# A change to a kernel

A Trainium2 kernel in Tile. Each change is traced through the code before it is run; then its result is given, and at the end why.

## The inputs

From the reference program:

~~~python
D_MODEL = 1024
BATCH = 1
SEQ = 1024
DEPTH = 2
GRID_W = 64
CTX_LEN = 256
HEAD_DIM = 64
ROPE_THETA = 10000.0
EPS = 1e-6
Q_BLOCK = 128
NEG_INF = -1e30
ATTN_SCALE = HEAD_DIM ** -0.5
A_HEADS = 8
A_KV_HEADS = 2
B_HEADS = 8
B_KV_HEADS = 2
B_WINDOW = 128
C_WIDTH = 512
C_CONV = 31
D_HEADS = 8
NA_KH = 8
NA_KW = 16
A_Q = A_HEADS * HEAD_DIM
A_KV = A_KV_HEADS * HEAD_DIM
B_Q = B_HEADS * HEAD_DIM
B_KV = B_KV_HEADS * HEAD_DIM
D_W = D_HEADS * HEAD_DIM
EVEN_WIDTHS = (A_Q, A_KV, A_KV, A_Q, B_Q, B_KV, B_KV, B_Q)
ODD_WIDTHS = (C_WIDTH, C_WIDTH, C_WIDTH, D_W, D_W, D_W, D_W)
EVEN_IN = sum(EVEN_WIDTHS)
ODD_IN = sum(ODD_WIDTHS)
EVEN_MIX = A_Q + B_Q
ODD_MIX = C_WIDTH + D_W
kernel_name = "hybrid_dit_ctx_prefix_attn_conv_natten"
_drawn_inputs = setup_inputs
def setup_inputs(seed: int = 0) -> dict:
    key = jax.random.key(seed)
    ks = jax.random.split(key, 24)
    n_even = (DEPTH + 1) // 2
    n_odd = DEPTH // 2
    f32 = jnp.float32
    def nrm(k, shape, scale):
        return jax.random.normal(k, shape, f32) * scale
    return {
        "x": nrm(ks[0], (BATCH, SEQ, D_MODEL), 1.0),
        "c": nrm(ks[1], (BATCH, D_MODEL), 1.0),
        "ctx": nrm(ks[2], (BATCH, CTX_LEN, D_MODEL), 1.0),
        "c_ctx": nrm(ks[3], (D_MODEL,), 1.0),
        "mod_w": nrm(ks[4], (DEPTH, D_MODEL, 3 * D_MODEL), 0.5 * D_MODEL ** -0.5),
        "mod_b": nrm(ks[5], (DEPTH, 3 * D_MODEL), 0.02),
        "norm_g": 1.0 + nrm(ks[6], (DEPTH, D_MODEL), 0.05),
        "ev_w_in": nrm(ks[7], (n_even, D_MODEL, EVEN_IN), D_MODEL ** -0.5),
        "ev_w_out": nrm(ks[8], (n_even, EVEN_MIX, D_MODEL), EVEN_MIX ** -0.5),
        "a_q_gain": 1.0 + nrm(ks[9], (n_even, HEAD_DIM), 0.05),
        "a_k_gain": 1.0 + nrm(ks[10], (n_even, HEAD_DIM), 0.05),
        "b_sink": nrm(ks[11], (n_even, B_HEADS), 0.5),
        "od_w_in": nrm(ks[12], (n_odd, D_MODEL, ODD_IN), D_MODEL ** -0.5),
        "od_w_out": nrm(ks[13], (n_odd, ODD_MIX, D_MODEL), ODD_MIX ** -0.5),
        "c_dw_w": nrm(ks[14], (n_odd, C_CONV, C_WIDTH), C_CONV ** -0.5),
        "c_dw_b": nrm(ks[15], (n_odd, C_WIDTH), 0.02),
        "c_ln_g": 1.0 + nrm(ks[16], (n_odd, C_WIDTH), 0.05),
        "c_ln_b": nrm(ks[17], (n_odd, C_WIDTH), 0.02),
        "d_rpb": nrm(ks[18], (n_odd, D_HEADS, 2 * NA_KH - 1, 2 * NA_KW - 1), 0.1),
        "final_g": 1.0 + nrm(ks[19], (D_MODEL,), 0.05),
    }
def setup_inputs(seed=0):
    import zlib
    import numpy as np
    out = dict(_drawn_inputs(seed))
    spreads = {}
    factors = {'ctx': 3.721,
     'mod_b': 5.993,
     'norm_g': 7.612,
     'a_q_gain': 8.0,
     'a_k_gain': 8.0,
     'b_sink': 8.0,
     'c_dw_b': 38.571,
     'c_ln_g': 23.102,
     'c_ln_b': 59.881,
     'd_rpb': 21.711}
    for name, (base, spread) in spreads.items():
        noise = np.random.default_rng([zlib.crc32(name.encode()), seed]).standard_normal(out[name].shape)
        drawn = base * np.exp(spread * noise) if base else spread * noise
        out[name] = __import__('jax').numpy.asarray(drawn.astype(out[name].dtype))
    for name, factor in factors.items():
        out[name] = (out[name] * factor).astype(out[name].dtype)
    return out
~~~

## The kernel

This version passes the check below. Parts that the changes do not touch are left out, as marked.

~~~python
import numpy as np
from contextlib import ExitStack
from itertools import chain
import concourse.bass as bass
import concourse.tile as tile
from concourse import mybir
from concourse._compat import with_exitstack
from concourse.masks import make_identity
F32 = mybir.dt.float32
F32R = mybir.dt.float32r
ALU = mybir.AluOpType
AF = mybir.ActivationFunctionType
# ... lines 13 to 15 left out
P = 128
DK = 8
# ... lines 18 to 20 left out
EPS = 1e-6
SCALE = 0.125
NEG = -1.0e30
CHUNKS = ((0, 256), (256, 512), (768, 512))
NA_LO = (0, 0, 0, 0, 2, 3, 4, 5)
# ... lines 26 to 32 stand in the diff
ORDER = (2, 3, 0, 1)
QORD = (2, 3, 4, 0, 5, 6, 1, 7, 8, 9)
class Group:
    def __init__(self, **k):
        self.__dict__.update(k)
@with_exitstack
def tile_kernel(ctx: ExitStack, tc: tile.TileContext, a, out):
    nc = tc.nc
    VE, SC, GP, PE, SY = nc.vector, nc.scalar, nc.gpsimd, nc.tensor, nc.sync
    cp = ctx.enter_context(tc.tile_pool(name="cp", bufs=1, reuse_waits="tile"))
    bigp = ctx.enter_context(tc.tile_pool(name="bigp", bufs=5))
    dp = ctx.enter_context(tc.tile_pool(name="dp", bufs=1, space=DRAM))
    ps = ctx.enter_context(tc.tile_pool(name="ps", bufs=2, space=PSUM))
# ... lines 46 to 52 stand in the diff
            tag = ("pp", "mx")[turn[0] // 2 % 2]
        return ps.tile([P, 512], F32, tag=tag, name=name, bufs=BUFS[tag])
    uid = [0]
    def nm(s):
        uid[0] += 1
        return f"{s}_{uid[0]}"
    def dram(name, shape, dt=F32):
        return dp.tile(shape, dt, tag=name, name=name)
    def const(name, shape, eng=SY, pool=None):
        t = (pool or cp).tile(shape, F32, tag=name, name=name)
        eng.dma_start(t, a[name])
        return t
    cc = const("cc", [P, DK, 2])
# ... lines 66 to 77 left out
    SC.activation(cth, cc, AF.Tanh, scale=0.5)
    VE.scalar_tensor_tensor(cth, cth, 1.0, cc, op0=ALU.add, op1=ALU.mult)
    VE.tensor_scalar(csil, cth, 0.5, None, op0=ALU.mult)
    csr = cp.tile([P, DK, 4], F32R, tag="csr", name="csr")
    VE.tensor_copy(csr[:, :, 0:2], csil)
    VE.tensor_tensor(csr[:, :, 2:4], csil, csr[:, :, 0:2].bitcast(F32), op=ALU.subtract)
    modT = [cp.tile([P, 24, 2], F32, tag=f"modT{l}", name=f"modT{l}") for l in range(2)]
    gs = [cp.tile([P, DK, 2], F32, tag=f"gs{l}", name=f"gs{l}") for l in range(2)]
    def mod_half(pool, l, part, j):
        pb = bank("pp", nm("pm"))
        c0 = part * 1024 + j * 512
        for d2 in range(4):
            k = (part * 8 + j * 4 + d2) % 3
            w = kvp.tile([P, NTOK], F32, tag=("KA", "KB", "VH")[k], name=nm("mw"))
# ... lines 92 to 97 left out
        SC.copy(row, pb[0:2, :])
# ... lines 99 to 103 left out
        dst = modT[l][:, o : o + 4, :]
        VE.tensor_tensor(dst, trv, modb[:, l, o : o + 4, None].broadcast_to([P, 4, 2]), op=ALU.add)
        if part == 1:
            VE.scalar_tensor_tensor(gs[l][:, j * 4 : j * 4 + 4, :], dst, 1.0,
                                    normg[:, l, j * 4 : j * 4 + 4, None].broadcast_to([P, 4, 2]),
                                    op0=ALU.add, op1=ALU.mult)
    def mod_half_v(pool, l, part, j, conds):
        c0 = part * 1024 + j * 512
        accs = [pool.tile([P, 512], F32, tag="macc", name=nm("macc"), bufs=2) for _ in conds]
        pre = []
        for dk in range(DK):
            if solo[0] and dk % 2 == 0:
                mk[0] = (mk[0] + 1) % 3
                w2 = kvp.tile([P, NTOK], F32, tag=("KA", "KB", "VH")[mk[0]], name=nm("mw"))[:, 0:1024]
                w2 = w2.rearrange("p (d n) -> p d n", d=2)
                SY.dma_start(w2, a["mod_w"][l, dk * P : (dk + 2) * P, c0 : c0 + 512].rearrange("(d p) n -> p d n", d=2))
# ... lines 120 to 125 stand in the diff
            for q, t in zip(conds, accs):
                if dk == 0:
                    VE.tensor_scalar(t, w, csil[:, dk, q : q + 1], None, op0=ALU.mult)
                else:
                    VE.scalar_tensor_tensor(t, w, csil[:, dk, q : q + 1], t, op0=ALU.mult, op1=ALU.add)
# ... lines 131 to 133 left out
        for n_, (q, t) in enumerate(zip(conds, accs)):
            if solo[0]:
                th = kvp.tile([P, 512], F32R, tag="QH", name=nm("mh"), bufs=3)
                tl = kvp.tile([P, 512], F32R, tag="QL", name=nm("ml"), bufs=3)
            else:
                th = a0.tile([P, 512], F32R, tag="ph", name=nm("mh"), bufs=LOOK0 + 1)
                tl = a0.tile([P, 512], F32R, tag="pl", name=nm("ml"), bufs=LOOK0 + 1)
            split(t, th, tl, "s", "g")
# ... lines 142 to 146 left out
            VE.tensor_tensor(modT[l][:, o : o + 4, q], tr[:, n_ * 8 : n_ * 8 + 8].rearrange("p (i c) -> p i c", c=2)[:, :, 0],
                             modb[:, l, o : o + 4], op=ALU.add)
            if part == 1:
                js = slice(j * 4, j * 4 + 4)
                VE.scalar_tensor_tensor(gs[l][:, js, q], modT[l][:, o : o + 4, q], 1.0, normg[:, l, js],
                                        op0=ALU.add, op1=ALU.mult)
        yield
    def newton_rsqrt(pool, v, n, tag):
        r = pool.tile([P, 16], F32, tag=tag + "r", name=nm("nr"), bufs=2)
        t = pool.tile([P, 16], F32, tag=tag + "t", name=nm("nt"), bufs=2)
        GP.tensor_tensor(r[:, :n], v, mhalf[:, :n], op=ALU.pow)
        VE.tensor_tensor(t[:, :n], r[:, :n], v, op=ALU.mult)
        VE.tensor_tensor(t[:, :n], t[:, :n], r[:, :n], op=ALU.mult)
# ... lines 160 to 162 left out
    def rstd_steps(pool, accs, n, tag, inv=1.0):
        nb = n // P
        tr = bank("tr", nm("trs"))
        for b in range(nb):
            for k, acc in enumerate(accs):
                PE.matmul(tr[:, 2 * b : 2 * b + 2], acc[:, b * P : (b + 1) * P], ones, start=(k == 0),
                          stop=(k == len(accs) - 1))
        v = pool.tile([P, 8], F32, tag="rbv", name=nm("rbv"), bufs=2)
        VE.tensor_scalar(v[:, :nb], tr[:, 0 : 2 * nb].rearrange("p (b two) -> p b two", two=2)[:, :, 0],
                         inv, EPS, op0=ALU.mult, op1=ALU.add)
        r = newton_rsqrt(pool, v[:, :nb], nb, "rb")
        yield
        yield
        bc = bank(tag, nm("bc"))
        for b in range(nb):
            PE.matmul(bc[:, b * P : (b + 1) * P], r[:, b : b + 1].broadcast_to([P, P]), ident, start=True, stop=True)
        return bc
    def run(gen):
        while True:
            try:
                next(gen)
            except StopIteration as e:
                return e.value
# ... lines 186 to 192 left out
    def Hs(h, part, tok, n, dk):
        c = 0 if tok < 256 else (1 if tok < 768 else 2)
        o = tok - CHUNKS[c][0]
        return h[c][part][:, dk, o : o + n]
    def split(src, hi, lo, heng="s", leng="g"):
        if heng == "s":
            SC.copy(hi, src)
        else:
            VE.tensor_copy(hi, src)
        (GP if leng == "g" else VE).tensor_tensor(lo, src, hi.bitcast(F32), op=ALU.subtract)
    def make_h(l, c, xs, bc, h):
        cond = 1 if c == 0 else 0
# ... lines 205 to 212 stand in the diff
        PE.matmul(o, ll, rh, start=False, stop=last)
    def load_w(pool, src, c0, nco, width, bufs, leng=lambda dk: "g", dks=range(DK), rb=3):
        wh, wl = {}, {}
        for dk in dks:
            raw = pool.tile([P, width], F32, tag="wr", name=nm("wr"), bufs=rb)
            SY.dma_start(raw[:, :nco], src[dk * P : (dk + 1) * P, c0 : c0 + nco])
            h = pool.tile([P, width], F32R, tag="wh", name=nm("wh"), bufs=bufs)
            lo = pool.tile([P, width], F32R, tag="wl", name=nm("wl"), bufs=bufs)
            split(raw[:, :nco], h[:, :nco], lo[:, :nco], "s", leng(dk))
            wh[dk] = h
            wl[dk] = lo
        return wh, wl
    def silu2(psrc, dst):
        SC.activation(dst, psrc, AF.Tanh, scale=0.5)
        VE.scalar_tensor_tensor(dst, dst, 1.0, psrc, op0=ALU.add, op1=ALU.mult)
    kvp = ctx.enter_context(tc.tile_pool(name="kvp", bufs=1, reuse_waits="tile"))
    bd = const("k_bd", [12, 512], SC, kvp)
    Ks, Vs = [], []
    def kv_tiles():
        v_tiles(kvp.tile([P, 10, P], F32R, tag="VH", name="VHt"), kvp.tile([P, 10, 64], F32R, tag="VL", name="VLt"))
        k_tiles(kvp)
    def v_tiles(VH, VL):
        GP.memset(VH[:, :, 64:128].bitcast(F32), 1.0)
        Vs.append((VH, VL))
    def k_tiles(pool):
        KA = pool.tile([P, NTOK], F32R, tag="KA", name=nm("KAt"))
        KB = pool.tile([P, NTOK], F32R, tag="KB", name=nm("KBt"))
        GP.memset(KB[64:68, :].bitcast(F32), 1.0)
# ... lines 241 to 250 left out
    def attn_prep(pool, g):
        QH = pool.tile([P, 512], F32R, tag="QH", name=nm("QH"), bufs=3)
        QL = pool.tile([P, 512], F32R, tag="QL", name=nm("QL"), bufs=3)
        g.QH, g.QL = QH, QL
        g.load_q(QH, QL)
        for _ in range(4):
            yield
        mp = pool.tile([P, 4, 4], F32, tag="mp", name=nm("mp"), bufs=2)
        yield from g.maxes(QH, mp)
        nr = 12 if g.sink is not None else 4
# ... lines 261 to 263 left out
        if g.sink is not None:
            sk1, sk8 = g.sink
            VE.tensor_tensor(m8, m8, sk8, op=ALU.max)
        VE.tensor_scalar(nmt[:, 0:4], m8, -1.0, None, op0=ALU.mult)
        if g.sink is not None:
            se = pool.tile([P, 4], F32, tag="se", name=nm("se"), bufs=2)
            VE.scalar_tensor_tensor(se, nmt[:, 0:4].bitcast(F32), SCALE, sk1, op0=ALU.mult, op1=ALU.add)
            SC.activation(se, se, AF.Exp)
            VE.tensor_copy(nmt[:, 4:8], se)
            VE.tensor_tensor(nmt[:, 8:12], se, nmt[:, 4:8].bitcast(F32), op=ALU.subtract)
        for _ in range(3):
            yield
        tr2 = bank("tr", nm("trn"))
        PE.transpose(tr2[0:nr, 0:P], nmt[:, 0:nr].bitcast(F32), ident)
        VE.tensor_tensor(QL[64 : 64 + nr, :].rearrange("p (h q) -> p h q", h=4),
                         tr2[0:nr, None, 0:P].broadcast_to([nr, 4, P]),
                         bd[0:nr, :].rearrange("p (h q) -> p h q", h=4), op=ALU.mult)
    def attn_gen(pool, groups, vshare, look, nexts=None):
        preps = [g.prep for g in groups]
        items = [(g, t) for g in groups for t in range(len(g.tiles))]
        pend = []
        cnt = [0]
        def flush():
            g, t, ph, pl = pend.pop(0)
            k, q0, n, _ = g.tiles[t]
            if t == 0:
                g.ov = bank("ov", nm("ov"))
                if g.load_v is not None:
# ... lines 292 to 297 left out
            PE.matmul(o, VH[:, k, :], pl[:, :n], start=False, stop=(last and g.sink is None))
            if last:
                if g.sink is not None:
                    PE.matmul(g.ov, g.skm(), g.QL[0:76, :], start=False, stop=True)
                r1 = pool.tile([P, 8, 32], F32, tag="r1", name=nm("r1"), bufs=1)
                r8 = pool.tile([P, 8], F32, tag="r8", name=nm("r8"), bufs=2)
                rb = pool.tile([P, 256], F32, tag="rb", name=nm("rb"), bufs=1)
# ... lines 305 to 308 left out
                VE.transpose(rb, r8[:, :, None].broadcast_to([P, 8, 32]))
                g.finish(g.ov, rb)
        for p in preps[:2]:
            for n_, _ in enumerate(p):
                if n_ % 2:
                    yield
        for gi, g in enumerate(groups):
# ... lines 316 to 320 left out
        for g, t in items:
# ... lines 322 to 325 left out
            st = bank("st", nm("st"))
# ... lines 327 to 353 left out
    def weave(main, nmain, fill, nfill, last=True):
        done = 0
        for k in range(nmain):
            next(main, None)
            while done * nmain < (k + 1) * nfill:
                next(fill, None)
                done += 1
        for _ in fill:
            pass
        if last:
            for _ in main:
                pass
# ... lines 366 to 376 left out
    a0 = a0x.enter_context(tc.tile_pool(name="a0", bufs=1, reuse_waits="tile"))
    sink = const("sink", [P, 8], SC, kvp)
    sink8 = kvp.tile([P, 8], F32, tag="sink8", name="sink8")
    VE.tensor_scalar(sink8, sink, 8.0, None, op0=ALU.mult)
    def load_kd(u):
        load_k(u, Kd[u][:, 0, :], Kd[u][:, 1, :])
    def group0(u, qb):
        isb = u >= 2
        def load_q(QH, QL):
            src = Qd[u][qb].rearrange("(e d) s a t -> d s e (a t)", e=2)
# ... lines 387 to 439 left out
        def finish(ov, rb):
            y = a0.tile([P, 2, P], F32, tag="y", name=nm("y"), bufs=1)
            for e in range(2):
                es = slice(e * 64, (e + 1) * 64)
                VE.tensor_tensor(y[es], den(ov[0:64, :], e), rb[es, :].rearrange("p (a q) -> p a q", a=2),
                                 op=ALU.mult)
            VE.scalar_tensor_tensor(y, y, 0.5, g.gt, op0=ALU.mult, op1=ALU.mult)
            fs, ts = slice(2 * u, 2 * u + 2), slice(qb * P, (qb + 1) * P)
            if u != ORDER[-1]:
                st_ = a0.tile([P, 2, 2, P], F32R, tag="ost", name=nm("ost"), bufs=2)
                split(y, st_[:, 0], st_[:, 1], "s", "v")
                for s_ in range(2):
                    SY.dma_start(Od[:, s_, fs, ts], st_[:, s_].bitcast(F32))
            else:
                c = 0 if qb < 2 else (1 if qb < 6 else 2)
                o = qb * P - CHUNKS[c][0]
                split(y, oh[c][0][:, fs, o : o + P], oh[c][1][:, fs, o : o + P], "s", "v")
# ... lines 457 to 460 left out
        g.prep = attn_prep(kvp, g)
        return g
    def attn0(u):
        load_kd(u)
        yield from attn_gen(a0, [group0(u, qb) for qb in QORD], 6, LOOK0)
    NSTEP = ((16, 168), (12, 84))
    with ExitStack() as p0x:
        w0p = p0x.enter_context(tc.tile_pool(name="w0p", bufs=1, reuse_waits="tile"))
        W0B = 8
        def load_w0(src, u, n):
            return load_w(w0p, a[src], u * n, n, 384, W0B, rb=2)
        with tc.tile_pool(name="st0", bufs=1, reuse_waits="tile") as st0:
            for c in range(3):
                h[c] = new_h(c)
            xraw = {}
            def load_x(c):
                t0, n = CHUNKS[c]
                if c == 2:
                    tags = ["pf"] * 2 + ["ph"] * 3 + ["pl"] * 3
                    xraw[c] = [a0.tile([P, n], F32, tag=t, name=nm("xr2"), bufs=2 if t == "pf" else LOOK0 + 1) for t in tags]
                else:
                    t = st0.tile([P, DK, n], F32, tag=f"xr{c}", name=f"xr{c}")
                    xraw[c] = [t[:, dk, :] for dk in range(DK)]
                    for d in range(0, DK, 4):
                        (SC, SY)[XQ].dma_start(t[:, d : d + 4, :],
                                     a["cT"][:, d : d + 4, :] if c == 0 else a["xT"][:, d : d + 4, 0:n])
                    return
                for dk in range(DK):
                    SC.dma_start(xraw[c][dk], a["xT"][:, dk, t0 - 256 : t0 - 256 + n])
            def norm_x(c):
                n = CHUNKS[c][1]
                acc = kvp.tile([P, 512], F32, tag="QH", name=nm("acc"), bufs=3)
                for dk in range(DK):
                    if dk == 0:
                        SC.activation(acc[:, :n], xraw[c][0], AF.Square)
                    else:
                        sq = kvp.tile([P, 512], F32, tag="QL", name=nm("sq"), bufs=3)
                        SC.activation(sq[:, :n], xraw[c][dk], AF.Square)
                        VE.tensor_tensor(acc[:, :n], acc[:, :n], sq[:, :n], op=ALU.add)
                return acc
            def norm_bc(c, acc):
                n = CHUNKS[c][1]
                return run(rstd_steps(st0, [acc], n, "st"))[:, :n]
            accs, bcs, mh = [], [], [(0, 0), (0, 1), (1, 0), (1, 1)]
            for ev in PLAN:
                if ev in "01":
                    load_x(int(ev))
                elif ev == "p":
                    SC.dma_start(modb, a["mod_b"])
                    SC.dma_start(normg, a["norm_g"])
                elif ev == "n":
                    accs.append(norm_x(len(accs)))
                elif ev == "w":
                    w0 = load_w0("ev_qkv", ORDER[0], 384)
                elif ev == "m":
                    mod_half(st0, 0, *mh.pop(0))
                elif ev == "b":
                    bcs.append(norm_bc(len(bcs), accs[len(bcs)]))
            load_x(2)
            for c in range(3):
                if c == 2:
                    bcs.append(norm_bc(2, norm_x(2)))
                make_h(0, c, lambda dk, c=c: xraw[c][dk], bcs[c], h[c])
        ap = p0x.enter_context(tc.tile_pool(name="p0", bufs=1, reuse_waits="tile"))
        kcs = const("k_cs", [P, 2, 8, 64], SY, ap)
        gain = const("gain", [P, 320], SY, ap)
        bmask = const("k_bm", [P, 384], SY, a0)
        bmt = a0.tile([P, 2, P], F32R, tag="bmt", name="bmt")
        sk = a0.tile([76, P], F32R, tag="sk", name="sk")
        identr = a0.tile([P, P], F32R, tag="identr", name="identr")
        cst = a0.tile([P, 512], F32, tag="pf", name="cst", bufs=2)
        SY.dma_start(cst[:, 0:256], a["k_bt"].rearrange("p a b -> p (a b)"))
        SY.dma_start(cst[0:76, 256:384], a["k_sk"])
        VE.tensor_copy(bmt, cst[:, 0:256].rearrange("p (a b) -> p a b", a=2))
        VE.tensor_copy(sk, cst[0:76, 256:384])
        VE.tensor_copy(identr, ident)
        tails = []
        beat = [0]
        mark = [None]
# ... lines 540 to 546 stand in the diff
                        next(mods, None)
        gw = {}
        def load_g0(u):
            wh, wl = {}, {}
            for d2 in range(4):
                h_ = a0.tile([P, 2, 256], F32R, tag="ph", name=nm("gh"), bufs=LOOK0 + 1)
                l_ = a0.tile([P, 2, 256], F32R, tag="pl", name=nm("gl"), bufs=LOOK0 + 1)
                raw = a0.tile([P, 2, 256], F32, tag="pf", name=nm("gr"), bufs=2)
                SY.dma_start(raw, a["ev_g"][2 * d2 * P : (2 * d2 + 2) * P, u * 256 : (u + 1) * 256]
                             .rearrange("(d p) n -> p d n", d=2))
                split(raw, h_, l_)
# ... lines 558 to 568 stand in the diff
                    mm3(pp[:, :n], wh[dk][:, ms_], wl[dk][:, ms_], Hs(h, 0, t0, n, dk), Hs(h, 1, t0, n, dk),
                        dk == 0, dk == DK - 1)
                    if dk % 3 == 1:
                        tick()
                        yield
                sg = ap.tile([P, 640], F32, tag="rt2", name=nm("sg"), bufs=2)
                silu2(pp[:, :n], sg[:, :n])
                mark[0] = SY.dma_start(Gs[u][:, m, t0 : t0 + n], sg[:, :n])
                for _ in range(2):
                    if tails:
                        qk_tail(*tails.pop(0))
        def proj_qkv(u, w):
            wh, wl = w or load_w0("ev_qkv", u, 384)
            for jp in range(5):
                pc = ap.tile([P, 2, 384], F32, tag="pc", name=nm("pc"), bufs=3)
                for jj in range(2):
                    j = 2 * jp + jj
                    pp = bank("pp", nm("pq"))
                    for dk in range(DK):
                        mm3(pp[:, :384], Hs(h, 0, j * P, P, dk), Hs(h, 1, j * P, P, dk), wh[dk], wl[dk],
                            dk == 0, dk == DK - 1)
                        if dk % 3 == 1:
                            tick()
                            yield
                    SC.copy(pc[:, jj, :], pp[:, 0:384])
                    if len(tails) > 2:
                        qk_tail(*tails.pop(0))
                p5 = pc[:, :, 0:320].rearrange("p j (h d) -> p j h d", d=64)
                t2 = ap.tile([P, 2, 5, 64], F32, tag="rt2", name=nm("rt2"), bufs=2)
                if u < 2:
                    SC.activation(t2, p5, AF.Square)
                    ss = ap.tile([P, 16], F32, tag="ss", name=nm("ss"), bufs=2)
                    s10 = ss[:, 0:10].rearrange("p (j h) -> p j h", j=2)
                    VE.tensor_reduce(s10, t2, axis=AX.X, op=ALU.add)
                    VE.tensor_scalar(ss[:, 0:10], ss[:, 0:10], 1.0 / 64.0, EPS, op0=ALU.mult, op1=ALU.add)
                    r = newton_rsqrt(ap, ss[:, 0:10], 10, "sr")
                    for i in range(10):
                        q5 = p5[:, i // 5, i % 5, :]
                        VE.scalar_tensor_tensor(q5, q5, r[:, i : i + 1], gain[:, i % 5 * 64 : (i % 5 + 1) * 64],
                                                op0=ALU.mult, op1=ALU.mult)
                vs = ap.tile([P, 2, 2, 64], F32R, tag="vs", name=nm("vs"), bufs=2)
                SC.copy(vs[:, 0], pc[:, :, 320:384])
                GP.tensor_tensor(vs[:, 1], pc[:, :, 320:384], vs[:, 0].bitcast(F32), op=ALU.subtract)
                SY.dma_start(Vd[u][:, :, 2 * jp : 2 * jp + 2], vs.bitcast(F32))
                if jp > 0:
                    s4 = p5.rearrange("p j h (i two) -> p j h i two", two=2)
                    d4 = t2.rearrange("p j h (i two) -> p j h i two", two=2)
                    k4 = kcs[:, 1, 2 * jp - 2 : 2 * jp, :].rearrange("p j (i two) -> p j i two", two=2)
                    for e in range(2):
                        for jj in range(2):
                            VE.tensor_tensor(d4[:, jj, :, :, e], s4[:, jj, :, :, 1 - e],
                                             k4[:, jj, None, :, e].broadcast_to([P, 5, 32]), op=ALU.mult)
                    VE.tensor_tensor(p5, p5, kcs[:, 0, 2 * jp - 2 : 2 * jp, None, :].broadcast_to([P, 2, 5, 64]),
                                     op=ALU.mult)
                    GP.tensor_tensor(p5, p5, t2, op=ALU.add)
                for jj in range(2):
                    tails.append((u, 2 * jp + jj, pc[:, jj, :]))
        def qk_tail(u, j, pc):
# ... lines 627 to 630 left out
            split(tr[:, 0:384], qs[:, 0, :], qs[:, 1, :], "s", "v")
            SY.dma_start(Qd[u][j].rearrange("p a b t -> p a (b t)"), qs[:, :, 0:256].bitcast(F32))
            mark[0] = SY.dma_start(Kd[u][:, :, j * P : (j + 1) * P], qs[0:64, :, 256:384].bitcast(F32))
        def mod_steps():
            for part in (2,):
                for j in range(2):
                    yield from mod_half_v(ap, 0, part, j, (0, 1))
            for part in range(3):
# ... lines 639 to 658 stand in the diff
    with tc.tile_pool(name="o0", bufs=1, reuse_waits="tile") as op_:
        U1 = ORDER[-1]
        early = [f for f in range(DK) if f // 2 != U1]
        final = [2 * U1, 2 * U1 + 1]
        x1 = []
        def load_oh():
            for c in range(3):
                t0, n = CHUNKS[c]
                oh[c] = new_h(c)
                for s_ in range(2):
                    for f0, f1 in ((0, final[0]), (final[1] + 1, DK)):
                        if f0 < f1:
                            SY.dma_start(oh[c][s_][:, f0:f1, :].bitcast(F32), Od[:, s_, f0:f1, t0 : t0 + n])
                            yield
            for c in range(3):
                t0, n = CHUNKS[c]
                x1.append(op_.tile([P, DK, n], F32, tag=f"x1_{c}", name=nm("x1"), bufs=1))
                SC.dma_start(x1[c], a["cT"] if c == 0 else a["xT"][:, :, t0 - 256 : t0 - 256 + n])
                yield
        WO = 8
        def out0(fs, e, c, wh, wl):
            n = CHUNKS[c][1]
            es = slice(e % 2 * P, (e % 2 + 1) * P)
            cond = 1 if c == 0 else 0
            pp = bank("pp", nm("po"))
            for f in fs:
                mm3(pp[:, :n], wh[f][:, es], wl[f][:, es], oh[c][0][:, f, :], oh[c][1][:, f, :], f == fs[0], f == fs[-1])
                if (f - fs[0]) % 3 == 1:
                    yield
            VE.scalar_tensor_tensor(x1[c][:, e, :], pp[:, :n], modT[0][:, 16 + e, cond : cond + 1], x1[c][:, e, :],
                                    op0=ALU.mult, op1=ALU.add)
        def out0_early():
            for e2 in range(4):
                w = load_w(op_, a["ev_wo"], e2 * 256, 256, 256, WO, dks=early)
# ... lines 693 to 720 stand in the diff
    lng = const("lng", [P, 4])
    lnb = const("lnb", [P, 4])
    fg = const("fg", [P, DK])
    Gc = dram("Gc", [P, 4, NLAT])
    Oc = dram("Oc", [P, 2, 4, NLAT])
    Uc = dram("Uc", [P, 4, NLAT])
# ... lines 727 to 731 left out
    with ExitStack() as l1x:
        wp = l1x.enter_context(tc.tile_pool(name="wp", bufs=1, reuse_waits="tile"))
        WB = 11
        lp = l1x.enter_context(tc.tile_pool(name="l1", bufs=1, reuse_waits="tile"))
        ident8 = lp.tile([P, P], F32R, tag="ident8", name="ident8")
        VE.tensor_scalar(ident8, ident, 8.0, None, op0=ALU.mult)
        def pair(name):
            return lp.tile([P, 2, 512], F32R, tag="pair", name=nm(name), bufs=4)
        def stage(name):
            turn[1] += 1
            if solo[0] and turn[1] % 2:
# ... lines 743 to 746 left out
        def proj1(wh, wl, m, c):
            t0, n = CHUNKS[c]
            pp = bank("pp", nm("p1"))
            es = slice(m * P, (m + 1) * P)
            for dk in range(DK):
                mm3(pp[:, :n], wh[dk][:, es], wl[dk][:, es], Hs(h1, 0, t0, n, dk), Hs(h1, 1, t0, n, dk),
# ... lines 753 to 760 left out
        def conv_proj(vp, i, U):
            GP.memset(U[:, 0:15], 0.0)
            GP.memset(U[:, NLAT + 15 : NLAT + 30], 0.0)
            for part, nco in ((0, 256), (256, 128)):
                wh, wl = load_w(wp, a["od_cv"], i * 384 + part, nco, 256, WB)
                for c in (1, 2):
                    t0, n = CHUNKS[c]
# ... lines 768 to 799 left out
        def ln_steps(vp, c):
# ... lines 801 to 815 left out
            for i in range(4):
# ... lines 817 to 819 left out
                else:
                    sq = vp.tile([P, 512], F32, tag="sql", name=nm("sql"), bufs=2)
# ... lines 822 to 825 left out
            bc = yield from rstd_steps(vp, [s1], 512, "st", 2.0)
            SC.copy(s2, bc)
            yield
            for i in range(4):
# ... lines 830 to 835 left out
                VE.scalar_tensor_tensor(uc[:, i], th, 1.0, uc[:, i], op0=ALU.add, op1=ALU.mult)
                VE.scalar_tensor_tensor(uc[:, i], uc[:, i], 0.25, gc, op0=ALU.mult, op1=ALU.mult)
                sp = pair("spo")
                split(uc[:, i], sp[:, 0], sp[:, 1], "s", "v")
                SY.dma_start(Oc[:, :, i, cs], sp.bitcast(F32))
                yield
        def d_proj(i):
            wh, wl = load_w(wp, a["od_d"], i * 512, 256, 256, WB)
            for m, dst in ((0, QD[i]), (1, KD[i])):
                for c in ((1, 2), (1, 2, 0))[m]:
                    t0, n = CHUNKS[c]
                    pp = yield from proj1(wh, wl, m, c)
                    sp = stage("sp")
                    split(pp[:, :n], sp[:, 0, :n], sp[:, 1, :n], "s", "v")
                    o = t0 - 256 if m == 0 else t0
                    SY.dma_start(dst[:, :, o : o + n], sp[:, :, :n].bitcast(F32))
            wh, wl = load_w(wp, a["od_d"], i * 512 + 256, 256, 256, WB)
            for c in (1, 2, 0):
                t0, n = CHUNKS[c]
                pp = yield from proj1(wh, wl, 0, c)
                vT = half("vT")
                SC.copy(vT[:, :n], pp[:, :n])
                if c > 0:
                    sg = half("sgd")
                    pp = yield from proj1(wh, wl, 1, c)
                    silu2(pp, sg)
                    SY.dma_start(GD[i][:, t0 - 256 : t0 - 256 + n], sg)
# ... lines 863 to 865 left out
                for j in range(n // P):
                    PE.transpose(tr[:, j * P : (j + 1) * P], vT[:, j * P : (j + 1) * P], ident)
                sp = stage("spv")
                split(tr[:, :n], sp[:, 0, :n], sp[:, 1, :n], "s", "v")
                SY.dma_start(VD[i].rearrange("p s j d -> p s (j d)")[:, :, t0 : t0 + n], sp[:, :, :n].bitcast(F32))
        with tc.tile_pool(name="cv", bufs=1, reuse_waits="tile") as vp:
            Us = []
            steps = []
            def convs():
                for i in range(4):
                    while len(Us) <= i:
                        yield
                    yield from conv_steps(vp, i, Us[i])
            bg = convs()
            for i in range(4):
                U = vp.tile([P, NLAT + 30], F32, tag="U", name=nm("U"), bufs=4)
                for _ in conv_proj(vp, i, U):
                    pump(2)
                Us.append(U)
            for _ in d_proj(0):
                pump(1)
            for _ in bg:
                pass
        with tc.tile_pool(name="ln", bufs=1, reuse_waits="tile") as vp:
            lnbh = vp.tile([P, 4], F32, tag="lnbh", name="lnbh")
            VE.tensor_scalar(lnbh, lnb, 0.5, None, op0=ALU.mult)
            ones5 = vp.tile([P, P], F32, tag="ones5", name="ones5")
            VE.memset(ones5, 1.0 / 512.0)
            def lns():
                for c in range(2):
                    yield from ln_steps(vp, c)
            bg = lns()
            for _ in d_proj(1):
                pump(1)
            for _ in bg:
                pass
        dpool = l1x.enter_context(tc.tile_pool(name="d1", bufs=1, reuse_waits="tile"))
        bm = dpool.tile([P, 14, P], F32, tag="bm", name="bm")
        GP.memset(bm[:, 12:14, :], 0.0)
# ... lines 905 to 925 left out
        def group1(hd, hf):
# ... lines 927 to 974 left out
            def bias(b, nb):
# ... lines 976 to 1040 left out
        solo[0] = False
        def out1_last(c):
            accs = [half("acc2") for _ in range(2)]
            for e in range(DK):
# ... lines 1045 to 1047 left out
                else:
                    sq = half("sq2")
# ... lines 1050 to 1052 left out
            bc = yield from rstd_steps(dpool, accs, 512, "pp")
            for e in range(DK):
                VE.scalar_tensor_tensor(x2[c][:, e, :], x2[c][:, e, :], fg[:, e : e + 1], bc, op0=ALU.mult, op1=ALU.mult)
                SY.dma_start(out[e * P : (e + 1) * P, c * 512 : (c + 1) * 512], x2[c][:, e, :])
                yield
        main = attn_gen(dpool, groups1, 3, LOOK1, {11: [], 12: [13, 14]})
        weave(main, 78, d_proj(2), 31, False)
        weave(main, 64, d_proj(3), 31, False)
        out1_alloc()
        weave(main, 64, out1_part(ocs, 0, range(4)), 32, False)
        for _ in range(2 * LOOK1 + 2):
            next(main)
        od_alloc()
        weave(main, 32, out1_part(od, 4, range(3)), 16, False)
        ws = [load_w(wp, a["od_wo"], e2 * 256, 256, 256, WB, lambda dk: "gv"[dk % 2], dks=[7]) for e2 in range(4)]
        weave(main, 32 - 2 * LOOK1 - 2, out1_last(0), 18)
        run(out1_last(1))
def _consts():
    f = np.float32
    t = np.arange(1024)
    row, col = (t // 64).astype(f), (t % 64).astype(f)
    freqs = (f(10000.0) ** (-np.arange(0, 32, 2).astype(f) / f(32))).astype(f)
    ang = np.concatenate([row[:, None] * freqs, col[:, None] * freqs], -1).astype(f)
# ... lines 1076 to 1079 left out
    k["k_cs"] = np.ascontiguousarray(
        np.stack([C.reshape(8, 128, 64), S.reshape(8, 128, 64)]).transpose(2, 0, 1, 3)).astype(f)
    q = np.arange(128)[:, None]
    kk = np.arange(128)[None, :]
    neg = f(NEG)
    z = np.zeros((128, 128), f)
    prev = np.where(kk >= q, f(0), neg)
    nxt = np.where(kk <= q, f(0), neg)
    k["k_bm"] = np.concatenate([prev, z, nxt], 1).astype(f)
    k["k_bt"] = np.ascontiguousarray(np.stack([prev.T, nxt.T], 1)).astype(f)
    k["k_bd"] = (np.arange(12)[:, None] % 4 == np.arange(512)[None, :] // 128).astype(f)
    sk = np.zeros((76, 128), f)
    sk[68:76, 64:] = 1
    k["k_sk"] = sk
    return k
def _bias_index():
    cq = np.arange(64)
    start = np.clip(cq - 8, 0, 48)
# ... lines 1098 to 1118 left out
_INS = ["x", "c", "ctx", "c_ctx", "mod_w", "mod_b", "norm_g", "ev_w_in", "ev_w_out", "a_q_gain", "a_k_gain",
        "b_sink", "od_w_in", "od_w_out", "c_dw_w", "c_dw_b", "c_ln_g", "c_ln_b", "d_rpb", "final_g"]
def _layout(i):
# ... lines 1122 to 1133 left out
    for base in (0, 1280):
        for kv in range(2):
            cols += [np.arange(base + kv * 256, base + kv * 256 + 256),
                     np.arange(base + 512 + kv * 64, base + 512 + kv * 64 + 64),
                     np.arange(base + 640 + kv * 64, base + 640 + kv * 64 + 64)]
        gcols.append(np.arange(base + 768, base + 1280))
    d["ev_qkv"] = w[:, np.concatenate(cols)]
    d["ev_g"] = w[:, np.concatenate(gcols)]
    d["ev_wo"] = i["ev_w_out"][0]
    d["gain"] = np.tile(np.concatenate([np.tile(i["a_q_gain"][0], 4), i["a_k_gain"][0]]), (P, 1))
    d["sink"] = np.tile(i["b_sink"][0][[0, 2, 1, 3, 4, 6, 5, 7]], (P, 1))
    w = i["od_w_in"][0]
    cv, dd = [], []
    for k in range(4):
        cv += [np.arange(b + k * P, b + (k + 1) * P) for b in (0, 512, 1024)]
        dd += [np.arange(b + k * P, b + (k + 1) * P) for b in (1536, 2048, 2560, 3072)]
    d["od_cv"] = w[:, np.concatenate(cv)]
    d["od_d"] = w[:, np.concatenate(dd)]
    d["od_wo"] = i["od_w_out"][0]
    d["taps"] = i["c_dw_w"][0].T.reshape(4, P, 31).transpose(1, 0, 2)
# ... lines 1154 to 1161 left out
def kernel(**inputs):
    import concourse.bacc as _bacc
    from concourse.bass_utils import run_bass_kernel_spmd as _run
    nc = _bacc.Bacc("TRN2", target_bir_lowering=False, num_devices=1)
    arrays, args = {}, {}
    for name, v in _layout(inputs).items():
# ... lines 1168 to 1174 stand in the diff
~~~

## The check

Each version is built for the chip and then run in the instruction-level simulator with its race detector on. The run must end, and the outputs must be finite and agree with the reference within bounds. A version can fail by a data race, a semaphore race, a deadlock, NaN or inf, wrong values, a read of memory that it has not written, or a refusal by the build. The simulator fills memory that was never written with NaN and refuses most reads of bytes that still belong to an earlier tile. Tile gives a tile its slot at its first write; tiles of one tag take their slots in the order in which the code first writes them, while other ready work may be reordered; a deadlock over slots is found when the kernel is built.

## Change 1, to the kernel above

~~~diff
--- before.py
+++ after.py
@@ -26,7 +26,12 @@
 NA_HI = (3, 4, 5, 6, 8, 8, 8, 8)
 LOOK0, LOOK1 = 3, 2
 MWB = 1
-TICK0, TICK1 = 1, 3
+NFILL = (39, 39, 30)
+GL = 30
+HV = "vgvvgvvg"
+O1 = (24,90,48,8)
+TICK0, TICK1 = 1, 4
+PACE = True
 PLAN = "01pnnwmmbmbm"
 XQ = 0
 MSP = "ffffffff"
@@ -46,7 +51,7 @@
     BUFS = {"pp": 2, "mx": 2, "st": 2, "ov": 1, "tr": 1}
     solo = [True]
     turn = [0, 0]
-    mk = [0]
+    mk, hold = [0], [0]
     def bank(tag, name):
         if tag == "pp" and solo[0]:
             turn[0] += 1
@@ -120,6 +125,7 @@
                 pre = [w2[:, 0, :], w2[:, 1, :]]
             if pre:
                 w = pre.pop(0)
+                hold[0] = len(pre)
             else:
                 w = pool.tile([P, 512], F32, tag="mw", name=nm("mw"), bufs=MWB)
                 SY.dma_start(w, a["mod_w"][l, dk * P : (dk + 1) * P, c0 : c0 + 512])
@@ -205,8 +211,13 @@
         for dk in range(DK):
             x = xs(dk)
             VE.scalar_tensor_tensor(x, x, gs[l][:, dk, cond : cond + 1], bc, op0=ALU.mult, op1=ALU.mult)
-            SC.activation(x, x, AF.Identity, bias=modT[l][:, dk, cond : cond + 1])
-            split(x, h[0][:, dk, :], h[1][:, dk, :], "s", "gv"[dk % 2])
+            shift = modT[l][:, dk, cond : cond + 1]
+            if HV[dk] == "v":
+                SC.activation(h[0][:, dk, :], x, AF.Identity, bias=shift)
+                VE.scalar_tensor_tensor(h[1][:, dk, :], x, shift, h[0][:, dk, :].bitcast(F32), op0=ALU.add, op1=ALU.subtract)
+            else:
+                SC.activation(x, x, AF.Identity, bias=shift)
+                split(x, h[0][:, dk, :], h[1][:, dk, :])
     def mm3(o, lh, ll, rh, rl, first, last):
         PE.matmul(o, lh, rh, start=first, stop=False)
         PE.matmul(o, lh, rl, start=False, stop=False)
@@ -540,7 +551,7 @@
         def tick():
             beat[0] += 1
             if beat[0] % (TICK0 if solo[0] else TICK1) == 0:
-                if mark[0] is None or solo[0]:
+                if mark[0] is None or solo[0] or not PACE:
                     next(mods, None)
                 else:
                     with tc.issue_after(mark[0].ins):
@@ -558,11 +569,12 @@
                 for d in range(2):
                     wh[2 * d2 + d], wl[2 * d2 + d] = h_[:, d, :], l_[:, d, :]
             return wh, wl
-        def proj_gate(u, m):
-            if m == 0:
+        def proj_gate(u, ms):
+            if u not in gw:
                 gw[u] = load_g0(u) if u == ORDER[0] else load_w0("ev_g", u, 256)
             wh, wl = gw[u]
-            for c, (t0, n) in enumerate(CHUNKS):
+            for m, c in ms:
+                t0, n = CHUNKS[c]
                 pp = bank("pp", nm("pg"))
                 for dk in range(DK):
                     ms_ = slice(m * P, (m + 1) * P)
@@ -639,20 +651,28 @@
                 for j in range(2):
                     yield from mod_half_v(ap, 1, part, j, (0, 1) if part < 2 else (0,))
         mods = mod_steps()
-        def fill0(u, w=None):
-            yield from proj_qkv(u, w)
-            yield from proj_gate(u, 0)
-        for _ in fill0(ORDER[0], w0):
+        def gblocks(k):
+            if k == 3:
+                return [], [(m, c) for c in range(3) for m in range(2)]
+            return [(0, c) for c in range(3)], [(1, c) for c in range(3)]
+        def fill0(k, w=None):
+            yield from proj_qkv(ORDER[k], w)
+            yield from proj_gate(ORDER[k], gblocks(k)[0])
+        for _ in fill0(0, w0):
             pass
         solo[0] = False
+        while hold[0]:
+            next(mods)
         kv_tiles()
         for k in range(4):
             u = ORDER[k]
             main = attn0(u)
             n0, n1 = NSTEP[u // 2]
-            weave(main, n0, proj_gate(u, 1), 9, False)
             if k < 3:
-                weave(main, n1, fill0(ORDER[k + 1]), 39)
+                weave(main, n0, proj_gate(u, gblocks(k)[1]), 9, False)
+                weave(main, n1, fill0(k + 1), NFILL[k])
+            else:
+                weave(main, GL, proj_gate(u, gblocks(k)[1]), 18, False)
         for _ in mods:
             pass
     h1 = [None] * 3
@@ -693,28 +713,37 @@
                 for e in (2 * e2, 2 * e2 + 1):
                     for c in range(3):
                         yield from out0(early, e, c, *w)
-        weave(main, 30, load_oh(), 15, False)
-        weave(main, NSTEP[U1 // 2][1] - 30, out0_early(), 72)
-        solo[0] = True
-        ws = [load_w(op_, a["ev_wo"], e2 * 256, 256, 256, WO, lambda dk: "gv"[dk % 2], dks=final) for e2 in range(4)]
-        for c in (1, 2, 0):
+        accs = {}
+        def final_proj(c):
             t0, n = CHUNKS[c]
-            accs = [kvp.tile([P, 512], F32, tag="QH", name=nm("acc1"), bufs=3)[:, :n] for _ in range(2)]
+            pool, tag, bufs = (a0, "ost", 2) if c == 1 else (kvp, "QH" if c else "QL", 3)
+            accs[c] = [pool.tile([P, 512], F32, tag=tag, name=nm("acc1"), bufs=bufs)[:, :n] for _ in range(2)]
             for e in range(DK):
-                for _ in out0(final, e, c, *ws[e // 2]):
-                    pass
+                yield from out0(final, e, c, *ws[e // 2])
                 if c > 0:
                     SY.dma_start(X1[:, e, t0 - 256 : t0 - 256 + n], x1[c][:, e, :])
                 if e < 2:
-                    SC.activation(accs[e], x1[c][:, e, :], AF.Square)
+                    SC.activation(accs[c][e], x1[c][:, e, :], AF.Square)
                 else:
                     sq = kvp.tile([P, 512], F32, tag="QL", name=nm("sq1"), bufs=3)
                     SC.activation(sq[:, :n], x1[c][:, e, :], AF.Square)
                     k = e % 2 if e < 7 else 0
-                    (GP if k else VE).tensor_tensor(accs[k], accs[k], sq[:, :n], op=ALU.add)
-            bc = run(rstd_steps(op_, accs, n, "st"))
+                    (GP if k else VE).tensor_tensor(accs[c][k], accs[c][k], sq[:, :n], op=ALU.add)
+        def norm_h(c):
+            n = CHUNKS[c][1]
+            bc = run(rstd_steps(op_, accs[c], n, "st"))
             h1[c] = new_h(c)
             make_h(1, c, lambda dk: x1[c][:, dk, :], bc[:, :n], h1[c])
+        weave(main, O1[0], load_oh(), 15, False)
+        weave(main, O1[1], out0_early(), O1[2], False)
+        ws = [load_w(op_, a["ev_wo"], e2 * 256, 256, 256, WO, lambda dk: "gv"[dk % 2], dks=final) for e2 in range(4)]
+        weave(main, sum(NSTEP[U1 // 2]) - GL - O1[0] - O1[1], final_proj(1), O1[3])
+        solo[0] = True
+        norm_h(1)
+        run(final_proj(2))
+        norm_h(2)
+        run(final_proj(0))
+        norm_h(0)
     a0x.close()
     taps = const("taps", [P, 4, 31])
     dwb = const("dwb", [P, 4])
@@ -1168,7 +1197,7 @@
         arrays[f"in_{name}_dram"] = v
         args[name] = nc.dram_tensor(f"in_{name}_dram", v.shape, mybir.dt.from_np(v.dtype), kind="ExternalInput").ap()
     out = nc.dram_tensor("out_0_dram", (1024, 1024), F32, kind="ExternalOutput").ap()
-    with tile.TileContext(nc, schedule_with_timeline_sim=True, trace_sim=True) as tc:
+    with tile.TileContext(nc, schedule_with_timeline_sim=True) as tc:
         tile_kernel(tc, args, out)
     r = _run(nc, [arrays], core_ids=[0])
     return np.ascontiguousarray(r.results[0]["out_0_dram"].T)[None]
~~~

### Trace

**Step 1. The hunks in order.**
- Constants: `NFILL`, `GL = 30`, `HV`, `O1` and `PACE` are new; `TICK1` goes from 3 to 4.
- `hold` is a new Python counter, set in `mod_half_v` from `len(pre)`. It concerns tags KA, KB and VH.
- `make_h`: for five of the eight dk, ACT writes h[0] directly and VE writes h[1] with one fused instruction.
- `tick`: `or not PACE` is added.
- `proj_gate(u, ms)`: takes a list of (m, c) blocks instead of one m. It touches `gw`, Gs, the pp banks and `tails`.
- `gblocks`/`fill0(k)`: distribute the gate blocks. For k = 3 the part in `fill0` is empty, and all six blocks go into the weave with attention.
- Layer-0 output: `final_proj` and `norm_h` are split, with accumulators in tags ost, QH and QL. `solo` is raised later.
- `trace_sim` is dropped.

**Step 2. `hold`.** Can `while hold[0]: next(mods)` run for ever, or leave a KA/KB/VH tile live? `pre` is filled with two views at even dk. The first pop sets hold to 1 and the second sets it to 0. `solo[0] = False` precedes the loop, so no new pair is loaded. An outstanding view is taken at the following dk, since `if pre:` comes first, and it is read by the VE instructions right after. The loop ends, and `kv_tiles()` then finds the tags without a pending reader.

**Step 3. `make_h`.** The stt has one SBUF tensor x, a [P,1] fp32 pointer `shift`, and a second SBUF tensor h[0] bitcast to F32; the output is F32R. All start at partition 0, so the two-quadrant hang does not arise. (x + shift) − hi is the same residue as before. On the "v" path x is left unshifted. In layer 1, x1 was already sent to X1 before the rescale and no later printed read of x1 exists. `HV` has 8 letters for DK = 8. Closed.

**Step 4. `PACE`.** `not PACE` is False, so `tick` behaves as before, with period 4. The remaining steps are drained by `for _ in mods`.

**Step 5. `proj_gate` weights.** `if u not in gw` loads at the first call. For k = 3, `fill0` calls `proj_gate(ORDER[3], [])`; the body loads `gw[1]` through eight wh/wl slots after the last qkv matmul of u = 1 has been emitted. The second call finds `gw[1]`. The weights are present.

**Step 6. What else did the moved blocks do?** The block body ends with `for _ in range(2): if tails: qk_tail(*tails.pop(0))`. Each block therefore emits up to two tails. `qk_tail` is what writes q and k to DRAM: `SY.dma_start(Qd[u][j]...)` and `mark[0] = SY.dma_start(Kd[u][:, :, j * P : (j + 1) * P], ...)`. Where do the tails get emptied for each u?

`proj_qkv` by hand, starting with no tails:
- jp 0: j = 0, 1 pop nothing; two are appended, length 2.
- jp 1: length 2 is not > 2, no pop; append, length 4.
- jp 2: j = 4 pops (3), j = 5 pops (2); append, length 4.
- jp 3: pops to 2; append, length 4.
- jp 4: pops to 2; append, length 4.

At the end four tails remain, for j = 6, 7, 8 and 9. Popped so far are j = 0 to 5.

**Step 7. k = 0, 1, 2.** `gblocks(k)[0]` gives three blocks, (0,0), (0,1), (0,2). They pop up to 2 + 2 + 2, so all four tails are emitted inside `fill0`. Kd[u] is whole before `attn0(u)` starts, for u = 2, 3 and 0.

**Step 8. k = 3, u = 1.** `fill0(3)` runs in the weave of k = 2 and ends with `proj_gate(1, [])`, whose loop has no trips. The four tails remain. The weave then drains the rest of `attn0(0)`; no printed line there pops a tail. Next, at k = 3: `main = attn0(u)` and `weave(main, GL, proj_gate(u, gblocks(k)[1]), 18, False)`.

In `weave`, trip k = 0 calls `next(main, None)` before any fill. The first statement of `attn0` is `load_kd(u)`, that is `load_k(u, Kd[u][:, 0, :], Kd[u][:, 1, :])`: all columns of Kd[1], hi and lo.

When do the missing writes come? A block yields three times (dk 1, 4, 7), so its tail pops run on the fourth, then the seventh `next(fill)`. `done * 30 < (k + 1) * 18` gives the fourth at trip k = 5 and the seventh at k = 10. Tiles 6 and 7 are thus emitted at trip 5, and 8 and 9 at trip 10, after the load of trip 0.

**Step 9. Does anything reorder this?** Could the tracker put the Kd writes ahead of the load? Dependences follow the order in which the code issues accesses: a read emitted before a write is a WAR, so the write waits for the read. The load cannot be held for a write not yet traced. The body of `load_k` is left out; the printed call hands it the full source, and prep of group 0 needs K in its `maxes` within the first trips anyway. In the version before, `proj_gate(u, 0)` stood inside `fill0` for every u and emptied the four tails, which closed this.

Is Kd[1] columns 768 to 1279 written earlier by anything else? The printed writer is `qk_tail` for that u alone, and u = 1 is projected only once. Those DRAM bytes have never been written when the load reads them.

**Step 10. Gs for k = 3.** The gate blocks of c = 1 finish at the tenth and thirteenth next (trips 15 and 20). The line that loads `g.gt` is left out, so whether it precedes them is not decided here.

**Step 11. Layer-0 output.** `final_proj(1)` uses "ost" with both slots, after attention's last `st_` use: u = ORDER[-1] takes the `oh` branch. For c = 2, two QH accumulators of three fit. For c = 0, two QL accumulators leave one QL slot for sq, which is enough since each sq is consumed directly. The main count is 184 − 30 − 24 − 90 = 40, positive.

**Step 12. Weighing.** The Kd read of step 8 is certain on every schedule, since program order fixes it, and it comes before the layer-0 output code. The load would bring K columns 768–1279 of u = 1 from memory never written, which the simulator fills with NaN. The forecast is a read of unwritten memory; NaN downstream is the same fault seen later.

Verdict before the run: it reads memory that it has not written, or goes out of bounds (chance of passing: 4 in 100).

### Result

The version produced NaN or inf.

~~~text
NonfiniteError: K1_139 has 32768 nan elements, 40%
~~~

## Trying a fix

Step 8 found this fault. K1_139 likely is the K tile of u = 1: four tails, j = 6 to 9, leave 4 × 128 of 1280 columns unwritten, which is the 40%, and 64 × 512 gives the 32768 elements. Step 10's order of the gate blocks, left undecided there, is changed beside it.

~~~diff
--- before.py
+++ after.py
@@ -654,9 +654,11 @@
         def gblocks(k):
             if k == 3:
-                return [], [(m, c) for c in range(3) for m in range(2)]
+                return [], [(m, c) for c in (1, 0, 2) for m in range(2)]
             return [(0, c) for c in range(3)], [(1, c) for c in range(3)]
         def fill0(k, w=None):
             yield from proj_qkv(ORDER[k], w)
             yield from proj_gate(ORDER[k], gblocks(k)[0])
+            while tails:
+                qk_tail(*tails.pop(0))
         for _ in fill0(0, w0):
             pass
~~~

`weave` exhausts `fill0(3)` before `attn0(1)` starts, so all ten tails precede the K load; for k below 3 the loop finds nothing. With chunk 1 first, both its gate blocks are emitted by trip 10, as before the change, rather than trip 20. Chunks 0 and 2 follow by trip 29, ahead of the later groups that likely read them. Tile sizes and counts stay. The remaining risk is a fault in the layer-0 output that the NaN hid. Chance of passing: 84 in 100.

The patched version passed the check.

The run confirms the drain: the patch cures the fault. It was not run on a chip. The four last tails now come in one burst after the paced trips of `weave`, without attention steps between them. The end of `proj_qkv` would serve too. The new chunk order guesses at the left-out `g.gt` load, and no run tested it alone. "by trip 29" is false: the last gate block ends, with its write to `Gs`, in the drain after trip 29.

## Why change 1 failed

Tile takes dependences from the order in which the code issues accesses. A load can wait only for writes issued before it; later writes merely wait behind the read. That order has to come from the code: every `qk_tail` of a u must be issued before its `load_kd(u)`. Before the change, the three blocks of `proj_gate(u, 0)` inside `fill0` supplied it. A chip would be harmed too (not run): it would load whatever the DRAM held there.

The trace in hindsight. The forecast named the right fault, though the run reported it as NaN or inf and not under the heading of a read of unwritten memory. Step 8 decided it, with the counts of steps 6 and 7, and these hold.

Step 9 rested partly on the left-out body of `load_k`; the message fits a load of the whole range. The line that names `K1_139` is left out as well; that it is the K tile of u = 1 is read from its counts. That the fault surfaces as NaN is what step 12 allowed for. Step 10's question about `g.gt` stays undecided: the patched version issues the chunk 1 blocks earlier and passes, which does not show that the old order was at fault. The layer-0 output of step 11 passes in the patched version.

To carry over. When work blocks are moved between a fill and the consumer that follows it, list the deferred side work those blocks also emit, here the `qk_tail` pops, and count whether every write that the first load reads has left the queue before that load.
